# A change to a kernel

A Trainium2 kernel in raw Bass. Each change is traced through the code before it is run; then its result is given, and at the end why.

## The inputs

From the reference program:

~~~python
D_MODEL = 1024
BATCH = 1
SEQ = 256
DEPTH = 2
CTX_LEN = 256
GRID_W = 64
HEAD_DIM = 64
A_Q_HEADS = 6
A_KV_HEADS = 2
F_GROUPS = 4
F_GROUP_CH = 64
C_Q_HEADS = 6
C_KV_HEADS = 2
WINDOW = 128
Q_BLOCK = 128
ROPE_THETA = 10000.0
AXIS_ROT = HEAD_DIM // 2
D_FF = -(-8 * D_MODEL // (3 * 256)) * 256
NORM_EPS = 1e-6
NEG_INF = -1e30
Q_A_W = A_Q_HEADS * HEAD_DIM
KV_A_W = A_KV_HEADS * HEAD_DIM
F_W = F_GROUPS * F_GROUP_CH
Q_C_W = C_Q_HEADS * HEAD_DIM
KV_C_W = C_KV_HEADS * HEAD_DIM
IN_WIDTH = Q_A_W + 2 * KV_A_W + F_W + Q_C_W + 2 * KV_C_W
MIX_WIDTH = Q_A_W + F_W + Q_C_W
NEG_INF_2 = -1e30
FORCE_SCORE = 1e6
DA_HEADS = 4
DA_HEAD_DIM = 64
DA_V_DIM = 2 * DA_HEAD_DIM
SSM_HEADS = 8
SSM_HEAD_DIM = 64
SSM_D_INNER = SSM_HEADS * SSM_HEAD_DIM
SSM_GROUPS = 2
SSM_STATE = 128
SSM_CONV = 4
SSM_CHUNK = 256
SSM_CONV_CH = SSM_D_INNER + 2 * SSM_GROUPS * SSM_STATE
NSA_HEADS = 8
NSA_KV_GROUPS = 2
NSA_HEAD_DIM = 64
NSA_CMP_BLOCK = 32
NSA_CMP_STRIDE = 16
NSA_SEL_BLOCK = 64
def setup_inputs(seed=0):
    out = dict(first_inputs(seed))
    for name, value in second_inputs(seed + 1).items():
        if name != "x":
            out[name + "_2"] = value
    return out
def setup_inputs(seed=0):
    import zlib
    import numpy as np
    out = dict(_drawn_inputs(seed))
    spreads = {}
    factors = {'g_mix': 2.932,
     'q_norm': 2.96,
     'k_norm': 3.81,
     'sink': 64.0,
     'nsa_q_gain_2': 4.528,
     'nsa_k_gain_2': 5.41,
     'mla_cq_gain_2': 3.252,
     'mla_qn_gain_2': 3.255,
     'mla_qr_gain_2': 3.277,
     'mla_kn_gain_2': 3.705,
     'mla_kr_gain_2': 4.889}
    for name, (base, spread) in spreads.items():
        noise = np.random.default_rng([zlib.crc32(name.encode()), seed]).standard_normal(out[name].shape)
        drawn = base * np.exp(spread * noise) if base else spread * noise
        out[name] = jnp.asarray(drawn.astype(out[name].dtype))
    for name, factor in factors.items():
        out[name] = (out[name] * factor).astype(out[name].dtype)
    return out
~~~

## The kernel

This version passes the check below. Parts that the changes do not touch are left out, as marked.

~~~python
import math
import numpy as np
import concourse.bass as bass
from concourse import mybir
F32 = mybir.dt.float32
F32R = mybir.dt.float32r
U32 = mybir.dt.uint32
ALU = mybir.AluOpType
ACT = mybir.ActivationFunctionType
AX_X = mybir.AxisListType.X
P = 128
T = 256
NT = T // P
D = 1024
KT = D // P
HD = 64
F = 2816
FC = F // P
NE = 8
EPS = 1e-6
NEG = -1e30
RING = 4
SLOT = 3 * KT * P
PIECE = KT * P
PC = 256
A_COLS = 1536
O_COLS = 1752
SSM_H = 8
N_CMP = T // 16 - 1
LAM_INIT = 0.8 - 0.6 * math.exp(-0.3 * 0)
def pack(fields):
    at, where = 0, {}
# ... lines 33 to 38 left out
ROWS1, N_ROWS1 = pack([("q_norm", 2 * HD), ("k_norm", 2 * HD), ("sink", 12)])
ROWS2, N_ROWS2 = pack([("da_q", HD), ("da_k", HD), ("da_lam", 4 * HD), ("subln", 128), ("dt_bias", 8),
                       ("a_log", 8), ("ssm_d", 8), ("nsa_q", HD), ("nsa_k", 3 * HD),
                       ("cq", 256), ("ckv", 128), ("qn", 128), ("qr", HD), ("kn", 128), ("kr", HD)])
N_ROWS = max(N_ROWS1, N_ROWS2)
CON1, N_CON1 = pack([("window", NT * 2 * T), ("dft_seq", NT * 2 * T), ("dft_cos", P), ("dft_sin", P),
                     ("rope_c", NT * HD), ("rope_s", NT * HD)])
CON2, N_CON2 = pack([("causal", NT * T), ("tri", NT * T), ("tri_mask", NT * T), ("rope_c", NT * HD),
                     ("rope_s", NT * HD), ("cmp_c", HD), ("cmp_s", HD), ("cmp_mask", NT * N_CMP),
                     ("cmp_valid", NT * N_CMP), ("iota", P), ("cmp_rep", P), ("cmp_block", 8)])
# ... lines 49 to 51 left out
        self.sem, self.base = nc.alloc_semaphore(name), 0
    def __call__(self, n):
        return self.sem, self.base + n
    def passed(self, n):
        self.base += n
class Chain:
    def __init__(self, eng, steps):
        self.eng, self.steps = eng, steps
    def __call__(self, ins):
        ins.then_inc(self.steps.sem, 1)
        self.steps.passed(1)
        self.eng.wait_ge(*self.steps(0))
class Stream:
    def __init__(self, src, n, width):
        self.src, self.n, self.width = src, n, width
class Program:
    def __init__(self, nc, ap):
        self.nc, self.ap = nc, ap
        def sb(name, *shape):
            return nc.alloc_sbuf_tensor(name, [P, *shape], F32)
# ... lines 72 to 78 left out
        self.proj = sb("proj", NT, 2056)
# ... lines 80 to 82 left out
        self.big = sb("big", 24 * T)
        self.srcH = nc.alloc_sbuf_tensor("src_hi", [P, KT, T], F32R)
        self.srcL = nc.alloc_sbuf_tensor("src_lo", [P, KT, T], F32R)
        self.actH = nc.alloc_sbuf_tensor("act_hi", [P, T], F32R)
        self.actL = nc.alloc_sbuf_tensor("act_lo", [P, T], F32R)
        self.sideH = nc.alloc_sbuf_tensor("side_hi", [P, KT, NE], F32R)
        self.sideL = nc.alloc_sbuf_tensor("side_lo", [P, KT, NE], F32R)
        self.wH = nc.alloc_sbuf_tensor("w_hi", [P, 3, PIECE], F32R)
        self.wL = nc.alloc_sbuf_tensor("w_lo", [P, 3, PIECE], F32R)
        self.work = sb("work", 3072)
# ... lines 93 to 96 left out
        self.rows = sb("rows", N_ROWS)
        self.con = sb("con", N_CON)
        self.xn = self.big[:, 4096:6144].rearrange("p (t d) -> p t d", t=NT)
        self.ident = sb("ident", P)
# ... lines 101 to 107 left out
        self.small = sb("small", 256)
        self.neg_half = sb("neg_half", 4 * SSM_H)
        self.slot = sb("slot", NT, 2 * NE + 2)
        self.weight = sb("weight", NT, 2 * NE + 2)
        self.sums = self.small[:, 32:34]
        self.stat = sb("stat", 4, 4)
        self.side = sb("side", KT, NE)
# ... lines 115 to 121 stand in the diff
        self.dn_loaded = [Signal(nc, f"dn_loaded{i}") for i in range(RING)]
        self.rider_loaded = [Signal(nc, f"rider_loaded{i}") for i in range(2)]
# ... lines 124 to 128 left out
        self.meansq, self.rstd, self.roots = Signal(nc, "meansq_ready"), Signal(nc, "rstd_ready"), 0
# ... lines 130 to 132 left out
    def sig(self, name):
        if name not in self.names:
            self.names[name] = Signal(self.nc, name)
        return self.names[name]
    def con_at(self, where, name, *shape):
        a, b = where[name]
        v = self.con[:, a:b]
        return v if not shape else v.rearrange("p (a b) -> p a b", a=shape[0])
    def row(self, where, name, i=0, n=None):
        a, b = where[name]
        n = n or b - a
        return self.rows[:, a + i * n:a + i * n + n]
    def col(self, name, i=0, n=KT):
        a = COLS[name][0]
        return self.cols[:, a + i * n:a + i * n + n]
# ... lines 148 to 151 left out
        src = self.ap[stream.src]
        src = src[c] if isinstance(c, int) else src[bass.ds(c, 1)].rearrange("o p f -> (o p) f")
        sp.dma_start(self.ring[:, slot, 0:stream.width], src).then_inc(self.slot_loaded[slot].sem, 16)
    def load_sides(self, sp, slot, chunk):
        src = self.ap["moe"]
        src = src[chunk] if isinstance(chunk, int) else src[bass.ds(chunk, 1)].rearrange("o p f -> (o p) f")
        sp.dma_start(self.ring[:, slot, 0:2 * PIECE], src[:, 0:2 * PIECE]).then_inc(self.slot_loaded[slot].sem, 16)
    def load_down(self, sp, slot, chunk):
        src = self.ap["moe"]
        src = src[chunk] if isinstance(chunk, int) else src[bass.ds(chunk, 1)].rearrange("o p f -> (o p) f")
        sp.dma_start(self.ring[:, slot, 2 * PIECE:SLOT], src[:, 2 * PIECE:SLOT]).then_inc(self.dn_loaded[slot].sem, 16)
    def load_stream(self, sp, riders=()):
# ... lines 164 to 194 left out
    with p.nc.Block(no_gpsimd_drain=True) as block:
        @block.scalar
        def _(act):
            for dst, src in jobs:
                act.dma_start(dst, src).then_inc(done.sem, 16)
            act.wait_ge(*done(16 * len(jobs)))
        @block.vector
        def _(dve):
            chain = Chain(dve, p.sig("dve_chain"))
            chain(dve.memset(p.neg_half[:], -0.5))
    done.passed(16 * len(jobs))
def start_loads(p, act, loads):
    for dst, src in loads:
        act.dma_start(dst, src).then_inc(p.sig("small_loaded").sem, 16)
# ... lines 209 to 221 left out
    ready, kept, turned, added = rider_signals(p)
# ... lines 223 to 228 left out
        mm = pe.matmul(p.ps[6 + n % 2][j:j + 32, 0:PC], p.wide[:, k, :], w[:, k, :], start=k < 4, stop=k >= 4)
    mm.then_inc(ready.sem, 1)
def rider_keep(p, dve, n):
    ready, kept, turned, added = rider_signals(p)
# ... lines 233 to 235 left out
    ready, kept, turned, added = rider_signals(p)
    pe.wait_ge(kept.sem, n + 1)
    for i in range(2):
        mm = pe.matmul(p.ps[6 + n % 2][:, PC + 2 * i:PC + 2 * i + 2], p.part[:, n % 2, i * P:i * P + P], p.sums,
                       start=True, stop=True)
    mm.then_inc(turned.sem, 1)
def rider_add(p, dve, n):
    ready, kept, turned, added = rider_signals(p)
# ... lines 244 to 248 left out
def norm_scales(p, l, kinds):
    def after(chain, dve):
        added = p.sig("rider_added")
        dve.wait_ge(added.sem, p.riders_done)
        for i in kinds:
            for r in range(2):
                a = (8, 32)[i]
                chain(dve.scalar_tensor_tensor(out=p.scl[:, i, r, :], in0=p.mod[:, l, a:a + 8, r], scalar=1.0,
                                               in1=p.col(("g_mix", "g_ffn")[i], l), op0=ALU.add, op1=ALU.mult))
    return after
# ... lines 259 to 282 left out
    ready, kept_v, kept_a = p.sig("ada_chunk_ready"), p.sig("ada_kept_dve"), p.sig("ada_kept_act")
# ... lines 284 to 288 left out
    with nc.Block(no_gpsimd_drain=True) as block:
        @block.sync
        def _(sp):
            p.load_stream(sp)
        @block.scalar
        def _(act):
            act.activation(p.small[:, 16:32], cT, ACT.Exp, scale=-1.0).then_inc(silu_e.sem, 1)
            start_loads(p, act, loads)
            for c in range(1, n, 2):
                act.wait_ge(*ready(c + 1))
                act.activation(part[:, c * PC:c * PC + PC], p.ps[c % 4][:, 0:PC], ACT.Copy).then_inc(kept_a.sem, 1)
            end_loads(p, act, loads)
        @block.gpsimd
        def _(pool):
            pool.memset(p.ones[:, :], 1.0).then_inc(p.sig("ones_ready").sem, 1)
# ... lines 304 to 351 left out
def rsqrt(p, dve, st):
    p.meansq.passed(1)
    p.rstd.passed(1)
    dve.wait_ge(*p.rstd(0))
def rsqrts(p, pool, widths, parts=P):
    for w in widths:
        p.roots += 1
        pool.wait_ge(p.meansq.sem, p.roots)
        v = p.small[0:parts, 0:w]
        pool.tensor_tensor(v, v, p.neg_half[0:parts, 0:w], ALU.pow).then_inc(p.rstd.sem, 1)
def rstd_of(p, chain, dve, src, n, junk, out):
    heads = src.shape[1]
    sq = junk[:, 0:heads * n].rearrange("p (h d) -> p h d", h=heads)
# ... lines 365 to 368 left out
def norm_rows(p, chain, eng, src, gains, junk, on_pool=False):
    parts, tiles, heads, n = src.shape
    first = 224 if on_pool else 0
    st = p.small[:, first:first + tiles * heads]
    st3 = st.rearrange("p (t h) -> p t h", t=tiles)
    sq = junk[:, 0:tiles * heads * n].rearrange("p (t h d) -> p t h d", t=tiles, h=heads)
    chain(eng.tensor_tensor(sq, src, src, ALU.mult))
    if on_pool:
        half = n // 2
# ... lines 378 to 388 left out
    for a, k, gain in gains:
        v = src[:, :, a:a + k, :]
        chain(eng.tensor_tensor(v, v, gain.unsqueeze(1).unsqueeze(1).broadcast_to([parts, tiles, k, n]), ALU.mult))
def rope_rows(chain, eng, src, cos, sin, tmp):
    parts, tiles, heads, n = src.shape
    h, size = n // 2, tiles * heads * n
    a, b = [tmp[:, i * size:(i + 1) * size].rearrange("p (t h d) -> p t h d", t=tiles, h=heads) for i in range(2)]
    def wide(t):
        return t.unsqueeze(2).broadcast_to([parts, tiles, heads, t.shape[2]])
    eng.tensor_tensor(b[:, :, :, 0:h], src[:, :, :, h:n], wide(sin[:, :, 0:h]), ALU.mult)
    eng.tensor_tensor(b[:, :, :, h:n], src[:, :, :, 0:h], wide(sin[:, :, h:n]), ALU.mult)
    chain(eng.tensor_tensor(a, src, wide(cos), ALU.mult))
    chain(eng.tensor_tensor(src, a, b, ALU.add))
def heads_of(proj, a, n, d=HD):
    return proj[:, :, a:a + n * d].rearrange("p t (h d) -> p t h d", h=n)
def head_norm(p, chain, dve, src, gain, junk, stat):
    parts, heads, n = src.shape
    st = stat[:, 0:heads]
# ... lines 407 to 410 left out
    parts, heads, n = src.shape
# ... lines 412 to 420 left out
class Normed:
    def __init__(self, rows, scale, bias=None, banks=(4, 5, 6, 7), final=None):
        self.rows, self.scale, self.bias, self.banks, self.final = rows, scale, bias, banks, final
        self.order, self.ready = tuple(range(KT)), tuple(range(1, KT + 1))
        self.stats = 2 if final is not None else 1
# ... lines 426 to 431 left out
        self.ready = tuple(counts) + (() if mix is None else (len(groups) + 1, len(groups) + 2))
# ... lines 433 to 439 left out
    chain = Chain(dve, p.sig("dve_chain"))
    st, h = p.small[:, 0:NT], h_tiles(p)
    def root(n):
        chain(dve.tensor_tensor_reduce(out=p.work[:, 0:D], in0=f.rows[:, 0, :], in1=f.rows[:, 0, :], scale=1.0,
                                       scalar=0.0, op0=ALU.mult, op1=ALU.add, accum_out=st[:, 0:1]))
# ... lines 445 to 469 left out
def normed_act(p, act, f, split, loads=()):
# ... lines 471 to 520 left out
    for j, (sources, _) in enumerate(f.groups):
# ... lines 522 to 536 left out
def turned_act(p, act, f, split, loads=()):
# ... lines 538 to 542 left out
        bank, high, low = turned_tiles(p, f, j)
# ... lines 544 to 560 left out
        bank, high, low = turned_tiles(p, f, j)
# ... lines 562 to 587 left out
def src_alone(p, f, loads=()):
    front_begins(p, f)
    with p.nc.Block(no_gpsimd_drain=True) as block:
        @block.gpsimd
        def _(pool):
            rsqrts(p, pool, [NT] * f.stats)
        @block.vector
        def _(dve):
            normed_dve(p, dve, f, lambda q: None)
        @block.scalar
        def _(act):
            normed_act(p, act, f, lambda q: None, loads)
            end_loads(p, act, loads)
        @block.tensor
        def _(pe):
            normed_pe(p, pe, f)
    front_passed(p, f)
def turn(p, groups):
    turned, kept_v, kept_a = p.sig("group_turned"), p.sig("group_kept_dve"), p.sig("group_kept_act")
    n = len(groups)
    with p.nc.Block(no_gpsimd_drain=True) as block:
        @block.tensor
        def _(pe):
            for j, (sources, _) in enumerate(groups):
                if j >= 4:
                    pe.wait_ge(*(kept_a if j % 2 else kept_v)((j - 4) // 2 + 1))
                for i, s in enumerate(sources):
                    parts, w = s.shape
                    mm = pe.transpose(p.ps[j % 4][0:w, i * P:i * P + parts], s, p.ident[0:parts, 0:parts])
                mm.then_inc(turned.sem, 1)
        @block.vector
        def _(dve):
            for j in range(0, n, 2):
                sources, dst = groups[j]
                dve.wait_ge(*turned(j + 1))
                dve.tensor_copy(dst, p.ps[j % 4][0:sources[0].shape[1], 0:dst.shape[1]]).then_inc(kept_v.sem, 1)
        @block.scalar
        def _(act):
            for j in range(1, n, 2):
                sources, dst = groups[j]
                act.wait_ge(*turned(j + 1))
                act.activation(dst, p.ps[j % 4][0:sources[0].shape[1], 0:dst.shape[1]],
                               ACT.Copy).then_inc(kept_a.sem, 1)
# ... lines 631 to 633 left out
def products(pe, out, pairs, start, stop):
    n = len(pairs)
    for i, ((ah, al), (bh, bl)) in enumerate(pairs):
        pe.matmul(out, ah, bh, start=start and i == 0, stop=False, skip_group_check=True)
        pe.matmul(out, ah, bl, start=False, stop=False, skip_group_check=True)
        mm = pe.matmul(out, al, bh, start=False, stop=stop and i == n - 1, skip_group_check=True)
    return mm
def split_side_hi(p, act):
    act.activation(p.sideH[:], p.side[:], ACT.Copy).then_inc(p.sig("side_hi").sem, 1)
# ... lines 643 to 668 stand in the diff
    diag = p.work[:, 1024:2048]
    with nc.Block(no_gpsimd_drain=True) as block:
        @block.sync
        def _(sp):
            p.load_stream(sp, riders)
        @block.gpsimd
        def _(pool):
            if is_norm:
                rsqrts(p, pool, [NT] * front.stats)
            if beside is not None:
                beside(pool, taken)
# ... lines 680 to 700 left out
        def _(pe):
            (normed_pe if is_norm else turned_pe)(p, pe, front)
            def product(c, k, m, start, stop):
                b = (2 * c + k // 4) % 3
                wh, wl = [v[:, b, :].rearrange("p (k n) -> p k n", k=4)[:, k % 4, :] for v in (p.wH, p.wL)]
                ms = slice(m * P, m * P + P)
# ... lines 707 to 711 left out
            for i, k in enumerate(front.order):
                if k // 4 not in [j // 4 for j in front.order[:i]]:
                    pe.wait_ge(*p.w_lo[k // 4](1))
                pe.wait_ge(*src_ready(front.ready[i]))
# ... lines 716 to 721 left out
            pe.sem_inc(ready.sem, 1)
# ... lines 723 to 726 left out
            for q in range(2, 2 * n):
                c, h, b = q // 2, q % 2, q % 3
                pe.wait_ge(*p.w_lo[b](q // 3 + 1))
                if h == 0 and c >= pairs_of_banks:
                    pe.wait_ge(*taken(c - pairs_of_banks + 1))
                for m in range(2):
                    for k in range(4 * h, 4 * h + 4):
                        mm = product(c, k, m, k == 0, k == KT - 1)
                mm.then_inc(p.w_used[b].sem, 1)
# ... lines 736 to 749 stand in the diff
            def low(q):
                g, b = g0 + q // 2, q % 3
                dve.wait_ge(*p.w_hi[b](q // 3 + 1))
                ins = dve.tensor_tensor(p.wL[:, b, :], p.ring[:, g % RING, (q % 2) * PIECE:(q % 2 + 1) * PIECE],
                                        p.wH[:, b, :].bitcast(F32), ALU.subtract)
                ins.then_inc(p.w_lo[b].sem, 1)
                if q % 2:
                    dve.wait_ge(*p.w_lo[b](q // 3 + 1))
                    dve.sem_inc(p.slot_free.sem, 1)
# ... lines 759 to 763 left out
            for c in range(n):
# ... lines 765 to 767 left out
                dve.wait_ge(*ready(c + 1))
                if c == 0 and gate is not None:
                    dve.wait_ge(*p.sig("gate_spread")(2))
                for m in range(2):
                    bank = p.ps[2 * (c % pairs_of_banks) + m][:, 0:PC]
                    cut = slice(c * PC, c * PC + PC)
                    if c >= n_tok:
                        ins = dve.tensor_copy(out_feat[:, 2 * (c - n_tok) + m, :], bank)
                    elif residual is None:
                        w = min(PC, out.shape[2] - out_at[c])
                        ins = dve.tensor_copy(out[:, m, out_at[c]:out_at[c] + w], bank[:, 0:w])
                    elif gate is None:
                        ins = dve.tensor_tensor(residual[:, m, cut], residual[:, m, cut], bank, ALU.add)
                    else:
                        y = p.work[:, m * PC:m * PC + PC]
                        chain(dve.tensor_tensor(y, bank, p.gates[:, 0, cut], ALU.mult))
                        ins = dve.tensor_tensor(residual[:, m, cut], residual[:, m, cut], y, ALU.add)
                ins.then_inc(taken.sem, 1)
                if 2 * c + 5 < 2 * n:
                    low(2 * c + 5)
                for r in at.get(c - 1, ()):
                    rider_add(p, dve, r)
                for r in at.get(c, ()):
# ... lines 791 to 803 stand in the diff
    if split:
        p.sig("side_hi").passed(1)
        sided.passed(1)
# ... lines 807 to 812 left out
def ffn(p, front, residual, gate=None, loads=(), riders=(), after=None):
# ... lines 814 to 822 left out
    at = {}
# ... lines 824 to 829 left out
    def bank(c, kind):
        return p.ps[4 + c % 2][:, kind * T:kind * T + T]
    with nc.Block(no_gpsimd_drain=True) as block:
        @block.sync
        def _(sp):
            p.load_stream(sp, riders)
        @block.gpsimd
        def _(pool):
            rsqrts(p, pool, [NT])
        @block.scalar
        def _(act):
# ... lines 841 to 847 left out
            for c in range(1, n + 1):
# ... lines 849 to 854 left out
                act.activation(th[:, (c - 1) % 2, :], bank(c - 1, GATE), ACT.Tanh, scale=0.5).then_inc(th_ready.sem, 1)
# ... lines 856 to 954 left out
def attention(p, items):
# ... lines 956 to 959 left out
    S = p.work[:, 0:1024].rearrange("p (b n) -> p b n", b=2)
# ... lines 961 to 969 left out
    with p.nc.Block(no_gpsimd_drain=True) as block:
# ... lines 971 to 1032 left out
        def _(act):
            for i in range(n + 1):
                if i < n:
                    it, st = items[i], p.stat[:, i % 4, :]
                    act.wait_ge(*negmax(i + 1))
                    if it.get("sink") is not None:
                        act.activation(st[:, 3:4], it["sink"], ACT.Exp, bias=st[:, 1:2]).then_inc(sunk.sem, 1)
# ... lines 1040 to 1057 left out
def heads_to_T(src, first, count, dst, d=HD):
    groups = []
    for h in range(0, count, 2):
        hs = range(h, min(h + 2, count))
        groups.append(([src[:, t, first + a * d:first + a * d + d] for a in hs for t in range(NT)],
                       dst(h, len(hs))))
# ... lines 1064 to 1089 stand in the diff
    nb = 4 if x_tokens else 2
    n = nb * P
# ... lines 1092 to 1118 left out
        return sum(sink_of(i) is not None for i in range(u))
# ... lines 1120 to 1123 left out
    with p.nc.Block(no_gpsimd_drain=True) as block:
        @block.gpsimd
        def _(pool):
            for b in range(nb):
                src, t = token_rows(b)
                for g, a in enumerate((512, 1408)):
                    pool.tensor_copy(v1[:, b, 2 * g:2 * g + 2, 0:HD],
                                     src[:, t, a:a + 2 * HD].rearrange("p (k d) -> p k d", k=2)
                                     ).then_inc(v_kept.sem, 1)
            pool.memset(v1[:, 0:nb, :, HD:HD + 1], 1.0).then_inc(v_kept.sem, 1)
# ... lines 1134 to 1227 left out
        def _(dve):
            chain = Chain(dve, p.sig("dve_chain"))
            chain(dve.tensor_scalar(p.neg_sink[:, :], p.row(ROWS1, "sink"), -1.0, None, ALU.mult))
            def maxima(u):
# ... lines 1232 to 1242 left out
                else:
# ... lines 1244 to 1246 left out
                    dve.tensor_tensor(st[:, 4:6], st[:, 2:4], ns, ALU.subtract).then_inc(negmax.sem, 1)
            def keep(u):
# ... lines 1249 to 1257 left out
                dve.tensor_tensor(proj[:, t, q_at(m):q_at(m) + P].rearrange("p (h d) -> p h d", h=2), o[:, :, 0:HD],
                                  st[:, 6:8].unsqueeze(2).broadcast_to([P, 2, HD]), ALU.mult).then_inc(done.sem, 1)
# ... lines 1260 to 1270 left out
def block1(p, first_loads, second_loads, last_loads):
    x, ctx = p.x, p.ctx
    px = p.proj[:, :, 0:A_COLS]
    pc = p.projc[:]
    def riders(first, places):
        p.riders_done = first + len(places)
        return [(m, first + i) for i, m in enumerate(places)]
    def mod(l, kind, r):
        return p.mod[:, l, 8 * kind:8 * kind + 8, r]
# ... lines 1280 to 1293 stand in the diff
            loads=() if l == 0 else last_loads, riders=riders(16, range(2, 21, 2)) if l == 0 else ())
        if l == 0:
            block1_attention(p, pc, l, False)
            linear(p, block1_mix(pc), 4, residual=ctx, gate=mod(l, 2, 1), riders=riders(26, (0, 0, 2, 2)))
            ffn(p, Normed(ctx, p.scl[:, 1, 1, :], mod(l, 3, 1), banks=(0, 1, 2, 3)), ctx, mod(l, 5, 1),
                riders=riders(30, range(2, 21, 2)), after=norm_scales(p, 1, (0, 1)))
def da_heads(p):
    def beside(pool, taken):
        chain, junk = pool_chain(p, pool), p.big[:, 0:2048]
        for i, name in enumerate(("da_q", "da_k")):
            pool.wait_ge(*taken(2 * i + 2))
            v = heads_of(p.proj, 512 * i, 8)
            norm_rows(p, chain, pool, v, [(0, 8, p.row(ROWS2, name))], junk, True)
            rope_rows(chain, pool, v, p.con_at(CON2, "rope_c", NT), p.con_at(CON2, "rope_s", NT), junk)
    return beside
def diff_attention(p):
    nc = p.nc
    proj, big = p.proj, p.big
# ... lines 1312 to 1314 left out
    junk = big[:, 2048:3072].rearrange("p (u t n) -> p u t n", u=4, t=NT)
# ... lines 1316 to 1319 left out
    AT = (0, P, 3 * P)
# ... lines 1321 to 1332 left out
    with nc.Block(no_gpsimd_drain=True) as block:
# ... lines 1334 to 1516 left out
        self.ad, self.ncs, self.u, self.z, self.z2, self.acc, self.neg_a, self.ex = tiny
def mamba_steps(p):
    return Steps(p.small)
def mamba(p):
    nc = p.nc
    raw = p.projc[:].rearrange("p t c -> p (t c)")[:, 0:KT * T].rearrange("p (k t) -> p k t", k=KT)
    cv, big = p.oT, p.big
# ... lines 1524 to 1531 left out
    junk = big[:, 4096:5120].rearrange("p (t g n) -> p t g n", t=NT, g=2)
# ... lines 1533 to 1548 left out
    with nc.Block(no_gpsimd_drain=True) as block:
# ... lines 1550 to 1634 left out
        def _(pool):
            for t in range(NT):
                pool.wait_ge(*meaned(t + 1))
                v = square[:, 2 * t:2 * t + 2]
                pool.tensor_tensor(v, v, p.neg_half[:, 0:2], ALU.pow).then_inc(rooted.sem, 1)
        @block.vector
        def _(dve):
# ... lines 1642 to 1689 left out
            for t in range(NT):
                v = square[:, 2 * t:2 * t + 2]
                dve.wait_ge(*squared(2 * t + 2))
                dve.tensor_scalar(v, v, 1.0 / T, EPS, ALU.mult, ALU.add).then_inc(meaned.sem, 1)
            for t in range(NT):
                dve.wait_ge(*rooted(t + 1))
                for g in range(2):
                    v = y[:, t, g * T:g * T + T]
                    ins = dve.scalar_tensor_tensor(out=v, in0=v, scalar=square[:, 2 * t + g:2 * t + g + 1],
# ... lines 1699 to 1705 left out
def even_layer(p, loads):
    raw = p.projc[:].rearrange("p t c -> p (t c)")[:, 0:KT * T].rearrange("p (k t) -> p k t", k=KT)
    linear(p, Normed(p.x, p.col("ev_mix"), final=p.gates[:, 0, :]), 8, 4, out=p.proj[:, :, 0:2048], out_feat=raw,
           side=p.proj[:, :, 2048:2056], loads=loads, beside=da_heads(p), split=True)
    diff_attention(p)
    y = mamba(p)
    linear(p, Turned([(cut_rows(p.proj, 0, 2), 0), (cut_rows(p.proj, 2 * P, 2), 2), (cut_rows(y, 0, 2), 4),
                      (cut_rows(y, 2 * P, 2), 6)]), 4, residual=p.x)
    ffn(p, Normed(p.x, p.col("ev_ffn"), banks=(0, 1, 2, 3)), p.x)
# ... lines 1715 to 1727 stand in the diff
    flat_cut = big[:, 2048:2048 + 2 * 32 * N_CMP]
    qT = big[:, 0:1024].rearrange("p (m n) -> p m n", m=4)
# ... lines 1730 to 1749 left out
    AT = (0, P, 3 * P)
# ... lines 1751 to 1776 left out
    with nc.Block(no_gpsimd_drain=True) as block:
        @block.gpsimd
        def _(pool):
            for w in range(2):
                for b in range(2):
                    a = 896 + 256 * w
                    pool.tensor_copy(v1[:, b, w, :, 0:HD], proj[:, b, a:a + P].rearrange("p (g d) -> p g d", g=2)
                                     ).then_inc(v_kept.sem, 1)
            for b in range(2):
                pool.memset(v1[:, b, :, :, HD:HD + 1], 1.0).then_inc(v_kept.sem, 1)
            rsqrts(p, pool, [2], parts=N_CMP)
# ... lines 1788 to 2001 left out
                    chain(dve.tensor_tensor(keys, keys, p.row(ROWS2, "nsa_k", 0, HD)[0:N_CMP, :].unsqueeze(1)
                                            .broadcast_to([N_CMP, 2, HD]), ALU.mult))
# ... lines 2004 to 2073 left out
def mla(p, w_uq, w_ukv):
    nc = p.nc
    proj = p.proj
# ... lines 2077 to 2080 left out
    big = p.big
    cT = big[:, 5120:5888].rearrange("p (k t) -> p k t", k=3)
    with nc.Block(no_gpsimd_drain=True) as block:
        @block.gpsimd
        def _(pool):
            rsqrts(p, pool, [NT, NT, NT])
        @block.vector
        def _(dve):
            chain = Chain(dve, p.sig("dve_chain"))
            for a, n, name in ((1304, 256, "cq"), (1560, 128, "ckv"), (1688, 64, "kr")):
                norm_rows(p, chain, dve, heads_of(proj, a, 1, n), [(0, 1, p.row(ROWS2, name))], p.work[:])
            rope_rows(chain, dve, heads_of(proj, 1688, 1), p.con_at(CON2, "rope_c", NT), p.con_at(CON2, "rope_s", NT),
                      p.work[:])
# ... lines 2094 to 2102 left out
    with nc.Block(no_gpsimd_drain=True) as block:
        @block.gpsimd
        def _(pool):
            rsqrts(p, pool, [4 * NT, 4 * NT, 4 * NT])
        @block.tensor
        def _(pe):
            for j, (dst, pairs) in enumerate(jobs):
                for i, (a, b) in enumerate(pairs):
                    mm = pe.matmul(p.ps[j][:, 0:dst.shape[1]], a, b, start=i == 0, stop=i == len(pairs) - 1)
                mm.then_inc(up.sem, 1)
        @block.vector
        def _(dve):
            chain = Chain(dve, p.sig("dve_chain"))
            for j, (dst, _) in enumerate(jobs):
                dve.wait_ge(*up(j + 1))
                chain(dve.tensor_copy(dst, p.ps[j][:, 0:dst.shape[1]]))
            qh, kh = heads_of(q, 0, 4, 192), heads_of(kv, 0, 4, 256)
            norm_rows(p, chain, dve, qh[:, :, :, 0:128], [(0, 4, p.row(ROWS2, "qn"))], p.work[:])
            norm_rows(p, chain, dve, qh[:, :, :, 128:192], [(0, 4, p.row(ROWS2, "qr"))], p.work[:])
            rope_rows(chain, dve, qh[:, :, :, 128:192], p.con_at(CON2, "rope_c", NT), p.con_at(CON2, "rope_s", NT),
                      p.work[:])
            norm_rows(p, chain, dve, kh[:, :, :, 0:128], [(0, 4, p.row(ROWS2, "kn"))], p.work[:])
# ... lines 2125 to 2129 left out
    def tiles(src, a, w):
# ... lines 2131 to 2145 left out
    return o
def route(p, gain):
# ... lines 2148 to 2159 stand in the diff
        def _(pool):
            pool.tensor_tensor(p.xn, p.xn, gain.unsqueeze(1).broadcast_to([P, NT, D]),
# ... lines 2162 to 2168 stand in the diff
                    pe.matmul(p.ps[1][:, lt * NE:lt * NE + NE], tri[:, t, lt * P:lt * P + P], hot[:, t, :],
                              start=t == 0, stop=t == NT - 1)
            for t in range(NT):
                mm = pe.matmul(p.ps[1][:, 2 * NE:3 * NE], tri[:, 0, P:2 * P], hot[:, t, :], start=t == 0,
                               stop=t == NT - 1)
# ... lines 2174 to 2207 stand in the diff
            chain(dve.tensor_scalar(slot[:, :, 0:NE], slot[:, :, 0:NE], -1.0, None, ALU.add))
            chain(dve.tensor_scalar(slot[:, :, NE:2 * NE], slot[:, :, 0:NE], -float(P), None, ALU.add))
            most = p.small[:, 49:50]
            chain(dve.tensor_reduce(most, p.ps[1][:, 2 * NE:3 * NE], AX_X, ALU.max))
            chain(dve.tensor_scalar(most, most, float(P), 4.0, ALU.is_gt, ALU.mult))
            chain(dve.tensor_scalar(most, most, 4.0, None, ALU.add))
# ... lines 2214 to 2221 stand in the diff
    DOWN = 2
    xn = p.xn
    big, work = p.big, p.work
# ... lines 2225 to 2239 left out
    def at(signal, i, n):
# ... lines 2241 to 2261 left out
    with nc.Block(no_gpsimd_drain=True) as block:
        @block.sync
        def _(sp):
            pairs = sp.value_load(p.trip[0:1, 0:1], min_val=4, max_val=8)
            with sp.Fori(1, pairs * rounds) as rnd:
                for r in range(RING):
                    for half in range(2):
                        sp.wait_ge(p.w_lo[half].sem, rnd * RING + (p.w_lo[half].base + r - 3))
# ... lines 2270 to 2409 left out
        def _(dve):
# ... lines 2411 to 2435 left out
            def step(i, b, r, first, last):
                k = b * FC + r
                def lo(m, piece, kind):
                    wh, wl = [v[:, kind, :] for v in sets[m % 2]]
                    dve.wait_ge(*at(p.w_hi[kind], i, m + 1))
                    dve.tensor_tensor(wl, piece, wh.bitcast(F32), ALU.subtract).then_inc(p.w_lo[kind].sem, 1)
# ... lines 2442 to 2446 left out
                bank = p.ps[2 + m % 2]
                if there(r, 2, first):
                    dve.wait_ge(*at(th_ready, i, m + 1))
# ... lines 2450 to 2453 left out
                if there(r, 2, first):
                    dve.wait_ge(*at(half_ready, i, m + 1))
                    if not (first and r < 4):
                        dve.wait_ge(*at(a_turned, i, m - 1))
# ... lines 2458 to 2460 left out
                if there(r, 3, first):
                    ts = slice((m % 2) * P, (m % 2) * P + P)
                    dve.wait_ge(*at(act_hi, i, m + 1))
                    dve.tensor_tensor(p.actL[:, ts], p.ps[4][:, 0:P], p.actH[:, ts].bitcast(F32),
                                      ALU.subtract).then_inc(act_ready.sem, 1)
# ... lines 2466 to 2485 left out
def odd_layer(p):
    w1 = [v.rearrange("p a d -> p (a d)").rearrange("p (i j) -> p i j", i=32) for v in (p.gates[:], p.ctx[:])]
    free = p.oT[:].rearrange("p k t -> p (k t)")
# ... lines 2489 to 2495 stand in the diff
    o = mla(p, w_uq, w_ukv)
    linear(p, Turned([(cut_rows(p.proj, 0, 2), 0), (cut_rows(p.proj, 2 * P, 2), 2), (cut_rows(o, 0, 2), 4),
                      (cut_rows(o, 2 * P, 2), 6)]), 4, residual=p.x, split=True, loads=[(p.ctx[:, 0, :], p.ap["od_ffn"].broadcast_to([P, D]))])
    src_alone(p, Normed(p.x, p.col("od_ffn")))
    route(p, p.ctx[:, 0, :])
    moe(p)
def build(nc, ap, dbg=None, upto=None):
# ... lines 2503 to 2523 left out
    with nc.Block(no_gpsimd_drain=True) as block:
        @block.sync
        def _(sp):
            sp.dma_start(ap["out"].rearrange("(t p) d -> p t d", p=P), p.x[:]).then_inc(stored.sem, 16)
            sp.wait_ge(*stored(16))
# ... lines 2529 to 2544 left out
    row, colp = (q // 64).astype(f), (q % 64).astype(f)
# ... lines 2546 to 2582 left out
    heads = np.concatenate([np.arange(h * HD, h * HD + HD) for h in order])
# ... lines 2584 to 2648 left out
~~~

## The check

Each version is built for the chip and then run in the instruction-level simulator with its race detector on. The run must end, and the outputs must be finite and agree with the reference within bounds. A version can fail by a data race, a semaphore race, a deadlock, NaN or inf, wrong values, a read of memory that it has not written, or a refusal by the build. The simulator fills memory that was never written with NaN and refuses most reads of bytes that still belong to an earlier tile.

## Change 1, to the kernel above

~~~diff
--- before.py
+++ after.py
@@ -115,7 +115,7 @@
         self.att = sb("att", 4, 8)
         self.neg_sink = sb("neg_sink", 12)
         self.trip = nc.alloc_sbuf_tensor("trip", [P, 2], mybir.dt.int32)
-        self.idx = nc.alloc_sbuf_tensor("idx", [P, 8], U32)
+        self.idx = nc.alloc_sbuf_tensor("idx", [P, 2 * NE], U32)
         self.psum = nc.alloc_psum_tensor("bank", [P, 8, 512], F32)
         self.ps = [self.psum[:, i, :] for i in range(8)]
         self.slot_loaded = [Signal(nc, f"slot_loaded{i}") for i in range(RING)]
@@ -643,26 +643,34 @@
 def split_side_lo(p, dve):
     dve.wait_ge(*p.sig("side_hi")(1))
     dve.tensor_tensor(p.sideL[:], p.side[:], p.sideH[:].bitcast(F32), ALU.subtract).then_inc(p.sig("side_lo").sem, 1)
-def side_product(p, pe):
-    for m in range(NT):
-        ms = slice(m * P, m * P + P)
-        mm = products(pe, p.ps[0][:, m * NE:m * NE + NE],
-                      [((p.srcH[:, k, ms], p.srcL[:, k, ms]), (p.sideH[:, k, :], p.sideL[:, k, :]))
-                       for k in range(KT)], True, True)
-    return mm
+def side_product(p, pe, bank):
+    mm = products(pe, bank[0:NE, 0:T],
+                  [((p.sideH[:, k, :], p.sideL[:, k, :]), (p.srcH[:, k, :], p.srcL[:, k, :])) for k in range(KT)],
+                  True, True)
+    mm.then_inc(p.sig("side_ready").sem, 1)
+def side_keep(p, dve, bank):
+    dve.wait_ge(*p.sig("side_ready")(1))
+    dve.tensor_copy(p.work[0:NE, 2560:2560 + T], bank[0:NE, 0:T]).then_inc(p.sig("side_kept").sem, 1)
+def side_turn(p, pe, bank):
+    pe.wait_ge(*p.sig("side_kept")(1))
+    for t in range(NT):
+        mm = pe.transpose(bank[:, t * NE:t * NE + NE], p.work[0:NE, 2560 + t * P:2560 + t * P + P], p.ident[0:NE, 0:NE])
+    mm.then_inc(p.sig("side_turned").sem, 1)
+def side_passed(p):
+    for name in ("side_ready", "side_kept", "side_turned"):
+        p.sig(name).passed(1)
 def linear(p, front, n_tok, n_feat=0, out=None, out_feat=None, residual=None, gate=None, side=None,
            out_at=None, loads=(), front_loads=(), beside=None, split=False,
-           riders=(), after=None):
+           riders=(), after=None, inline=None):
     nc = p.nc
     ready, taken, src_ready = p.sig("chunk_ready"), p.sig("chunk_taken"), p.sig("src_ready")
     n, g0 = n_tok + n_feat, p.used
-    total = n + (1 if side is not None else 0)
     out_at = out_at or [c * PC for c in range(n_tok)]
     is_norm = isinstance(front, Normed)
     sided = p.sig("side_lo")
     split_at = min(3, n - 1)
     front_begins(p, front)
-    pairs_of_banks = 3 if riders or gate is not None else 4
+    pairs_of_banks = 3 if riders or gate is not None or side is not None else 4
     at = {}
     for m, r in riders:
         at.setdefault(m, []).append(r)
@@ -736,14 +744,15 @@
                 if h:
                     pe.wait_ge(*p.w_used[b](q // 3 + 1))
                     pe.sem_inc(ready.sem, 1)
+                    if side is not None and c == n - 3:
+                        pe.wait_ge(*sided(1))
+                        side_product(p, pe, p.ps[6])
+                    if side is not None and c == n - 2:
+                        side_turn(p, pe, p.ps[7])
                     for r in at.get(c - 1, ()):
                         rider_turn(p, pe, r)
                     for r in at.get(c, ()):
                         rider_product(p, pe, r)
-            if side is not None:
-                pe.wait_ge(*taken(n))
-                pe.wait_ge(*sided(1))
-                side_product(p, pe).then_inc(ready.sem, 1)
         @block.vector
         def _(dve):
             chain = Chain(dve, p.sig("dve_chain"))
@@ -791,13 +800,19 @@
                     rider_keep(p, dve, r)
                 if c == split_at and split:
                     split_side_lo(p, dve)
+                if side is not None and c == n - 3:
+                    side_keep(p, dve, p.ps[6])
+                if inline is not None:
+                    inline(dve, chain, c)
             if after is not None:
                 after(chain, dve)
             if side is not None:
-                dve.wait_ge(*ready(n + 1))
-                dve.tensor_copy(side, p.ps[0][:, 0:NT * NE].rearrange("p (m n) -> p m n", m=NT)).then_inc(taken.sem, 1)
-    ready.passed(total)
-    taken.passed(total)
+                dve.wait_ge(*p.sig("side_turned")(1))
+                dve.tensor_copy(side, p.ps[7][:, 0:NT * NE].rearrange("p (m n) -> p m n", m=NT))
+    ready.passed(n)
+    taken.passed(n)
+    if side is not None:
+        side_passed(p)
     front_passed(p, front)
     if gate is not None:
         spread_passed(p)
@@ -1064,26 +1079,52 @@
     return groups
 def pool_chain(p, pool):
     return Chain(pool, p.sig("pool_chain"))
-def x_heads1(p, proj, l):
+def square_sums(p, chain, dve, src, junk, st):
+    parts, tiles, heads, n = src.shape
+    sq = junk[:, 0:tiles * heads * n].rearrange("p (t h d) -> p t h d", t=tiles, h=heads)
+    chain(dve.tensor_tensor(sq, src, src, ALU.mult))
+    chain(dve.tensor_reduce(st.rearrange("p (t h) -> p t h", t=tiles), sq, AX_X, ALU.add))
+def mean_squares(p, dve, st, n):
+    dve.tensor_scalar(st, st, 1.0 / n, EPS, ALU.mult, ALU.add).then_inc(p.meansq.sem, 1)
+def scale_heads(chain, dve, src, st):
+    parts, tiles, heads, n = src.shape
+    chain(dve.tensor_tensor(src, src, st.rearrange("p (t h) -> p t h", t=tiles).unsqueeze(3)
+                            .broadcast_to([parts, tiles, heads, n]), ALU.mult))
+def gain_heads(chain, dve, src, gain):
+    parts, tiles, heads, n = src.shape
+    chain(dve.tensor_tensor(src, src, gain.unsqueeze(1).unsqueeze(1).broadcast_to([parts, tiles, heads, n]), ALU.mult))
+def x_heads1(p, proj, l, loads):
     def beside(pool, taken):
         chain, junk = pool_chain(p, pool), p.big[:, 0:2048]
-        norm_rows(p, chain, pool, heads_of(proj, 0, 8), [(0, 6, p.row(ROWS1, "q_norm", l, HD)),
-                                                         (6, 2, p.row(ROWS1, "k_norm", l, HD))], junk, True)
-        for a in (0, 896):
-            rope_rows(chain, pool, heads_of(proj, a, 8), p.con_at(CON1, "rope_c", NT), p.con_at(CON1, "rope_s", NT),
-                      junk)
+        if loads:
+            pool.wait_ge(*p.sig("small_loaded")(16 * len(loads)))
+        pool.wait_ge(*taken(2))
+        src = heads_of(proj, 0, 8)
+        norm_rows(p, chain, pool, src, [(0, 6, p.row(ROWS1, "q_norm", l, HD)), (6, 2, p.row(ROWS1, "k_norm", l, HD))],
+                  junk, True)
+        rope_rows(chain, pool, src, p.con_at(CON1, "rope_c", NT), p.con_at(CON1, "rope_s", NT), junk)
+    return beside
+def x_turns1(p, proj, queries):
+    def beside(pool, taken):
+        rope_rows(pool_chain(p, pool), pool, heads_of(proj, 896, 8), p.con_at(CON1, "rope_c", NT),
+                  p.con_at(CON1, "rope_s", NT), p.big[:, 0:2048])
+        rsqrts(p, pool, [16 if queries else 4])
     return beside
 def ctx_heads1(p, proj, l, queries):
-    gains = [(0, 6, p.row(ROWS1, "q_norm", l, HD)), (6, 2, p.row(ROWS1, "k_norm", l, HD))]
     src = heads_of(proj, 0, 8) if queries else heads_of(proj, 6 * HD, 2)
-    with p.nc.Block(no_gpsimd_drain=True) as block:
-        @block.gpsimd
-        def _(pool):
-            rsqrts(p, pool, [16 if queries else 4])
-        @block.vector
-        def _(dve):
-            norm_rows(p, Chain(dve, p.sig("dve_chain")), dve, src,
-                      gains if queries else [(0, 2, gains[1][2])], p.work[:])
+    st = p.small[:, 0:16 if queries else 4]
+    first = 1 if queries else 0
+    def inline(dve, chain, c):
+        if c == first:
+            square_sums(p, chain, dve, src, p.work[:, 0:1024], st)
+            mean_squares(p, dve, st, HD)
+        if c == first + 1:
+            rsqrt(p, dve, st)
+            scale_heads(chain, dve, src, st)
+            if queries:
+                gain_heads(chain, dve, src[:, :, 0:6, :], p.row(ROWS1, "q_norm", l, HD))
+            gain_heads(chain, dve, src[:, :, src.shape[2] - 2:, :], p.row(ROWS1, "k_norm", l, HD))
+    return inline
 def cut_rows(rows, a, n):
     return [rows[:, t, a + i * P:a + i * P + P] for i in range(n) for t in range(NT)]
 def block1_attention(p, proj, l, x_tokens):
@@ -1280,14 +1321,14 @@
     adaln(p, first_loads)
     for l in range(2):
         linear(p, Normed(x, p.scl[:, 0, 0, :], mod(l, 0, 0)), 6, out=px, loads=second_loads if l == 0 else (),
-               riders=riders(0, (0, 0, 2, 2, 4, 4)) if l == 0 else ())
+               beside=x_heads1(p, px, l, second_loads if l == 0 else ()), riders=riders(0, (0, 0, 2, 2, 4, 4)) if l == 0 else ())
         ctx_src = Normed(ctx, p.scl[:, 0, 1, :], mod(l, 0, 1))
         if l == 0:
-            linear(p, ctx_src, 6, out=pc, beside=x_heads1(p, px, l), riders=riders(6, (0, 0, 2, 2, 4, 4)),
-                   after=norm_scales(p, l, (1,)))
+            linear(p, ctx_src, 6, out=pc, beside=x_turns1(p, px, True), riders=riders(6, (0, 0, 2, 2, 4, 4)),
+                   after=norm_scales(p, l, (1,)), inline=ctx_heads1(p, pc, l, True))
         else:
-            linear(p, ctx_src, 3, out=pc, out_at=[256, 512, 1280], beside=x_heads1(p, px, l))
-        ctx_heads1(p, pc, l, l == 0)
+            linear(p, ctx_src, 3, out=pc, out_at=[256, 512, 1280], beside=x_turns1(p, px, False),
+                   inline=ctx_heads1(p, pc, l, False))
         block1_attention(p, px, l, True)
         linear(p, block1_mix(px), 4, residual=x, gate=mod(l, 2, 0), riders=riders(12, (0, 0, 2, 2)) if l == 0 else ())
         ffn(p, Normed(x, p.scl[:, 1, 0, :], mod(l, 3, 0), banks=(0, 1, 2, 3)), x, mod(l, 5, 0),
@@ -1715,13 +1756,27 @@
 def nsa_heads(p):
     def beside(pool, taken):
         chain, junk = pool_chain(p, pool), p.big[:, 0:2048]
-        for a, n, gain, chunks in ((0, 8, p.row(ROWS2, "nsa_q"), 2), (768, 2, p.row(ROWS2, "nsa_k", 1, HD), 4),
-                                   (1024, 2, p.row(ROWS2, "nsa_k", 2, HD), 5)):
-            pool.wait_ge(*taken(chunks))
-            v = heads_of(p.proj, a, n)
-            norm_rows(p, chain, pool, v, [(0, n, gain)], junk, True)
-            rope_rows(chain, pool, v, p.con_at(CON2, "rope_c", NT), p.con_at(CON2, "rope_s", NT), junk)
+        pool.wait_ge(*taken(2))
+        v = heads_of(p.proj, 0, 8)
+        norm_rows(p, chain, pool, v, [(0, 8, p.row(ROWS2, "nsa_q"))], junk, True)
+        rsqrts(p, pool, [8])
+        rope_rows(chain, pool, v, p.con_at(CON2, "rope_c", NT), p.con_at(CON2, "rope_s", NT), junk)
     return beside
+def nsa_keys(p):
+    keys = [heads_of(p.proj, 768 + 256 * w, 2) for w in range(2)]
+    st = p.small[:, 0:8]
+    def inline(dve, chain, c):
+        if c in (3, 4):
+            square_sums(p, chain, dve, keys[c - 3], p.work[:, 0:256], st[:, 4 * (c - 3):4 * (c - 3) + 4])
+        if c == 4:
+            mean_squares(p, dve, st, HD)
+        if c == 5:
+            rsqrt(p, dve, st)
+            for w in range(2):
+                scale_heads(chain, dve, keys[w], st[:, 4 * w:4 * w + 4])
+                gain_heads(chain, dve, keys[w], p.row(ROWS2, "nsa_k", 1 + w, HD))
+                rope_rows(chain, dve, keys[w], p.con_at(CON2, "rope_c", NT), p.con_at(CON2, "rope_s", NT), p.work[:, 512:1024])
+    return inline
 def nsa(p, w1, w2):
     nc = p.nc
     proj, big = p.proj, p.big
@@ -2148,12 +2203,17 @@
     nc = p.nc
     slot, weight = p.slot, p.weight
     logits = p.small[:, 0:16].rearrange("p (t e) -> p t e", t=NT)
-    top = p.small[:, 16:24]
-    idx = p.small[:, 24:32]
+    top = p.small[:, 16:32].rearrange("p (t e) -> p t e", t=NT)
+    at = p.small[:, 32:36].rearrange("p (t c) -> p t c", t=NT)
+    found = p.idx[:, :].rearrange("p (t e) -> p t e", t=NT)
+    less, share = p.small[:, 48:50], p.small[:, 50:52]
+    best, rest = p.small[:, 52:54], p.small[:, 54:56]
     hot = p.small[:, 64:80].rearrange("p (t e) -> p t e", t=NT)
+    first = p.small[:, 80:96].rearrange("p (t e) -> p t e", t=NT)
+    second = p.small[:, 96:112].rearrange("p (t e) -> p t e", t=NT)
     iota = p.con_at(CON2, "iota")[:, 0:NE]
     tri = p.con_at(CON2, "tri", NT)
-    logit, diff, ex, chosen, counted, routed = (p.sig("logits"), p.sig("top_diff"), p.sig("top_exp"),
+    diff, ex, chosen, counted, routed = (p.sig("top_diff"), p.sig("top_exp"),
                                                 p.sig("tokens_chosen"), p.sig("tokens_counted"), p.sig("routed"))
     with nc.Block(no_gpsimd_drain=True) as block:
         @block.gpsimd
@@ -2162,7 +2222,8 @@
                                ALU.mult).then_inc(p.sig("gained").sem, 1)
         @block.tensor
         def _(pe):
-            side_product(p, pe).then_inc(logit.sem, 1)
+            side_product(p, pe, p.ps[0])
+            side_turn(p, pe, p.ps[2])
             pe.wait_ge(*chosen(1))
             for lt in range(NT):
                 for t in range(NT):
@@ -2174,34 +2235,37 @@
             mm.then_inc(counted.sem, 1)
         @block.scalar
         def _(act):
-            for t in range(NT):
-                act.wait_ge(*diff(t + 1))
-                act.activation(p.small[:, 49:50], p.small[:, 48:49], ACT.Exp).then_inc(ex.sem, 1)
+            act.wait_ge(*diff(1))
+            act.activation(share, less, ACT.Exp).then_inc(ex.sem, 1)
         @block.vector
         def _(dve):
             chain = Chain(dve, p.sig("dve_chain"))
             chain(dve.memset(slot[:], -1.0))
             chain(dve.memset(weight[:], 0.0))
-            dve.wait_ge(*logit(1))
-            chain(dve.tensor_copy(logits, p.ps[0][:, 0:16].rearrange("p (t e) -> p t e", t=NT)))
+            side_keep(p, dve, p.ps[0])
+            dve.wait_ge(*p.sig("side_turned")(1))
+            chain(dve.tensor_copy(logits, p.ps[2][:, 0:16].rearrange("p (t e) -> p t e", t=NT)))
             for t in range(NT):
-                chain(dve.max(top, logits[:, t, :]))
-                chain(dve.max_index(p.idx[:, :], top, logits[:, t, :]))
-                chain(dve.tensor_copy(idx, p.idx[:, :]))
-                dve.tensor_tensor(p.small[:, 48:49], top[:, 1:2], top[:, 0:1], ALU.subtract).then_inc(diff.sem, 1)
-                first, second = p.small[:, 52:60], p.small[:, 80:88]
-                chain(dve.tensor_scalar(first, iota, idx[:, 0:1], None, ALU.is_equal))
-                chain(dve.tensor_scalar(second, iota, idx[:, 1:2], None, ALU.is_equal))
-                chain(dve.tensor_tensor(hot[:, t, :], first, second, ALU.add))
-                dve.wait_ge(*ex(t + 1))
-                chain(dve.tensor_scalar(p.small[:, 50:51], p.small[:, 49:50], 1.0, None, ALU.add))
-                chain(dve.reciprocal(p.small[:, 50:51], p.small[:, 50:51]))
-                chain(dve.tensor_tensor(p.small[:, 51:52], p.small[:, 50:51], p.small[:, 49:50], ALU.mult))
-                chain(dve.tensor_scalar(first, first, p.small[:, 50:51], None, ALU.mult))
-                chain(dve.tensor_scalar(second, second, p.small[:, 51:52], None, ALU.mult))
-                for half in range(2):
-                    chain(dve.tensor_tensor(weight[:, t, half * NE:half * NE + NE], first, second, ALU.add))
-            dve.sem_inc(chosen.sem, 1)
+                ins = dve.max(top[:, t, :], logits[:, t, :])
+            chain(ins)
+            dve.tensor_tensor(less, top[:, :, 1], top[:, :, 0], ALU.subtract).then_inc(diff.sem, 1)
+            for t in range(NT):
+                ins = dve.max_index(found[:, t, :], top[:, t, :], logits[:, t, :])
+            chain(ins)
+            chain(dve.tensor_copy(at, found[:, :, 0:2]))
+            lanes = iota.unsqueeze(1).broadcast_to([P, NT, NE])
+            dve.tensor_tensor(first, lanes, at[:, :, 0:1].broadcast_to([P, NT, NE]), ALU.is_equal)
+            chain(dve.tensor_tensor(second, lanes, at[:, :, 1:2].broadcast_to([P, NT, NE]), ALU.is_equal))
+            dve.tensor_tensor(hot, first, second, ALU.add).then_inc(chosen.sem, 1)
+            dve.wait_ge(*ex(1))
+            chain(dve.tensor_scalar(best, share, 1.0, None, ALU.add))
+            chain(dve.reciprocal(best, best))
+            chain(dve.tensor_tensor(rest, best, share, ALU.mult))
+            chain(dve.tensor_tensor(first, first, best.unsqueeze(2).broadcast_to([P, NT, NE]), ALU.mult))
+            chain(dve.tensor_tensor(second, second, rest.unsqueeze(2).broadcast_to([P, NT, NE]), ALU.mult))
+            for half in range(2):
+                ins = dve.tensor_tensor(weight[:, :, half * NE:half * NE + NE], first, second, ALU.add)
+            chain(ins)
             dve.wait_ge(*counted(1))
             cum = p.ps[1][:, 0:16].rearrange("p (t e) -> p t e", t=NT)
             chain(dve.tensor_tensor(slot[:, :, 0:NE], cum, hot[:], ALU.mult))
@@ -2214,8 +2278,9 @@
             chain(dve.tensor_copy(p.trip[:, 0:1], most))
             chain(dve.tensor_scalar(most, most, -3.0, None, ALU.add))
             dve.tensor_copy(p.trip[:, 1:2], most).then_inc(routed.sem, 1)
-    for s, k in ((logit, 1), (diff, 2), (ex, 2), (chosen, 1), (counted, 1), (routed, 1)):
+    for s, k in ((diff, 1), (ex, 1), (chosen, 1), (counted, 1), (routed, 1)):
         s.passed(k)
+    side_passed(p)
 def moe(p):
     nc = p.nc
     g0 = p.used
@@ -2489,7 +2554,7 @@
     w2 = free[:, 1536:1664].rearrange("p (k j) -> p k j", k=2)
     w_uq = free[:, 0:1536].rearrange("p (k c) -> p k c", k=2)
     w_ukv = p.projc[:].rearrange("p t c -> p (t c)")[:, 2048:3072]
-    linear(p, Normed(p.x, p.col("od_mix")), 7, out=p.proj[:, :, 0:O_COLS], beside=nsa_heads(p), loads=[
+    linear(p, Normed(p.x, p.col("od_mix")), 7, out=p.proj[:, :, 0:O_COLS], beside=nsa_heads(p), inline=nsa_keys(p), loads=[
                    (w1[0], p.ap["cmp_w1"][:, 0]), (w1[1], p.ap["cmp_w1"][:, 1]), (w2, p.ap["cmp_w2"]),
                    (w_uq, p.ap["w_uq"]), (w_ukv, p.ap["w_ukv"]), (p.side[:], p.ap["router"])])
     nsa(p, w1, w2)
~~~

### Trace

1. Hunks in order.
 - `idx` grows from 8 to 2*NE = 16 words.
 - `side_product` now writes `bank[0:8, 0:256]`. `side_keep` copies it to `work[0:8, 2560:2816]`, and `side_turn` transposes it back to `[128, 8]` per tile. Three new signals are `side_ready`, `side_kept`, `side_turned`.
 - `linear`: the tail side step and its `taken(n)` wait go, the hooks at c = n-3 and n-2 use banks 6 and 7, `pairs_of_banks` becomes 3 with a side, and `inline` is added.
 - `square_sums`, `mean_squares`, `scale_heads`, `gain_heads` are new. `x_heads1` is split into `x_heads1` and `x_turns1`, and `ctx_heads1` becomes an inline.
 - `block1` calls are rewired.
 - `nsa_heads` is cut to the queries and `nsa_keys` runs on DVE.
 - `route` handles both tiles at once, with new `small` ranges.

2. Side product shapes. The stationary operand is `sideH[:, k, :]`, [128, 8], and the moving one is `srcH[:, k, :]`, [128, 256]. The output is [8, 256] fp32, 1 KiB of one 2 KiB bank. Both operands are F32R as before. `side_turn` takes [8, 128] with `ident[0:8, 0:8]` and writes [128, 8] at columns 0 and 8. The second transpose may clear bits of the bank, but the Trainium skill's PSUM page says clearing touches bits and not data, and nothing accumulates. The final view `ps[7][:, 0:16]` as (m n) matches the layout.

3. Banks with the side. Only `even_layer` passes `side`; n = 12. With three pairs, chunks use banks 0 to 5. Could bank 6 or 7 still be read by the front (`banks` default 4..7)? The first chunk's products wait on `src_ready(front.ready[i])` for every k, so the front's evacuation is over long before c = 9. Gate or rider calls already used three pairs with the same loop, and the DVE index is `2 * (c % pairs_of_banks) + m`. The PE's bank line in `product` is left out.

4. Does the side hook deadlock? At c = 9 PE waits `sided(1)`, which DVE raises at c = split_at = 3. PE increments `ready` to 10 before issuing the side product, so DVE c = 9 can proceed, run `low(23)`, then `side_keep`. `low(23)` needs `w_hi[2]` for q = 23, whose buffer is released by `w_used[2]` of q = 20. PE runs q = 20 at c = 10, h = 0, before `side_turn` (after q = 21), and needs only `taken(8)` there. Low(20) and low(21) belong to iterations before DVE c = 9; low(21) is c = 8. PE then waits `side_kept(1)`, DVE gets there, and there is no cycle.

5. Work bytes. `work[2560:2816]` lies inside 3072. `diag` is 1024:2048, and the Pool's beside uses `big[0:2048]`. A front that used the upper part would have ended by c = 9. `side_ready`, `side_kept`, `side_turned` each get one increment per use and one `passed` after tracing.

6. The final side copy has lost its increment and there is no wait on it inside the block. Its reader is Pool's first instruction in `diff_attention`, in the next block. DVE executes it in its queue and the Block closes after; only the Pool drain is switched off by `no_gpsimd_drain`. The closing code of Block is not printed, and the order rests on it.

7. `x_heads1`. Heads 0..7 are columns 0:512, chunks 0 and 1, so `taken(2)` is right. For l = 0 the rows may still be arriving from `second_loads`: `small_loaded(16 * len(loads))` waits for the full sum, and all increments are needed, so no partial count passes. The gpsimd block is traced before the scalar one, so the base is not yet moved by `end_loads`. For l = 1 the tables are already in. Pool stats sit at `small[224:240]`. `sums` is 32:34. Scratch `big[0:2048]` is clear of `xn` at 4096. The same scratch already ran beside riders in the context call.

8. `x_turns1` ropes columns 896:1408 of px, complete since the previous block, and then runs `rsqrts`. Does the root count match? Front: one `meansq`, one `rstd`. Inline: one each, `roots` +1. Widths are 16 = 2*8 with queries and 4 = 2*2 without, equal to the `st` widths. The rope last step is chained before the pow, and `rsqrt` on DVE waits for `rstd`.

9. `ctx_heads1` with queries: at c = 1 columns 0:512 are written, junk `work[0:1024]` is exactly 2*8*64, and the front's own use of it is over since `ready(2)` was met. At c = 2 DVE waits for the root. Pool in that block waits on nothing later from DVE. Is the RAW on the bank copies ordered? The copies carry `taken` but DVE does not wait on it itself. The preceding `low(2 * c + 5)` at c = 1 is q = 7, odd, and contains a wait on `w_lo` of an instruction issued after the copies. DVE is strict FIFO, and the skill's VectorE page says an intervening DVE op or a semaphore removes the stale read.

10. Without queries n = 3: chunk 0 lands at 256:512 and heads lie at 384:512, so c = 0 suffices. `low(5)` runs since 5 < 6, with its wait. The root is consumed at c = 1, inside the loop. `src[:, :, 0:]` gets the key gain.

11. `nsa_keys`: columns 768:896 are in chunk 3 and 1024:1152 in chunk 4. n = 7; `low(11)` and `low(13)` precede at c = 3 and 4 (13 < 14). Stats are 4 + 4 in `small[0:8]`, root width 8. Rope scratch is 2*256 words in `work[512:1024]`. Pool holds proj 0:512 and DVE the keys, disjoint. Pool waits `meansq` after c = 4 and DVE waits `rstd` at c = 5; neither waits backward.

12. `route`. Ranges: logits 0:16, top 16:32, at 32:36, less 48:50, share 50:52, best 52:54, rest 54:56, hot 64:80, first 80:96, second 96:112. `at` covers `sums`, whose riders ended in block1. `most` at 49 overlaps `less`, but DVE has waited `ex(1)`. `sideL` was made in the mla-side `linear` with `split=True`.

13. Unchained pairs in `route`: `max` t = 0 then t = 1, with a chain on the last; `max_index` likewise; `first` then `second` chained; the `weight` halves likewise. Each reader follows a completed later instruction, the form `rope_rows` uses. `less` is unchained but its reader on ACT waits `diff(1)`. `hot` increments `chosen` and PE waits on it; DVE's later read comes after `counted(1)`, which follows from it. Counts of one for `diff` and `ex` match `passed`. `found[:, :, 0:2]` to `at` is a u32 to fp32 copy, [P, 2, 2] both sides.

14. Banks in `route`: logits 0, turned 2, counts 1. DVE reads bank 0 after `side_ready` and bank 2 after `side_turned`; bank 1 is written only after `chosen`. No bank is shared at one time. `idx` adds 32 bytes per partition.

15. Weighing: no certain fault was found. The riskiest new access is the DVE inline read of freshly copied head columns, closed by the `w_lo` wait in `low` ahead of it; next is the Pool's early use of tables, closed by the `small_loaded` wait. Remaining doubt lies in the left-out lines of `linear` and Block. The forecast is a pass.

Verdict before the run: it passes the check (chance of passing: 77 in 100).

### Result

The version passed the check. It also gave the right result on a Trainium2 chip.

## Why change 1 passed

A near version failed with a data race:

~~~text
RaceCondition: Single-core race (core 0)
READ(rows) without proper synchronization with prior op WRITE(rows) that updates small_loaded to 112, but this READ only waited on small_loaded >= 48. The prior op is SDMA packets on HWDGE queue of Activation (qActDynamicHW) engines 0,1,2,3,4,5,6,7,8,9,10,11,12,13,14,15 (#6 on engine 0).
Prior Instruction I-379 : ACT DMACopy out=[dt.float32@rows_set:[[1560, 128], [1, 268]]] in=[dt.float32@in_rows1_set:[[0, 128], [1, 268]]] queue=qActDynamicHW mode=Copy oob_is_err=True cce_op=AluOpType.bypass single_packet=False ant_dge_precooked=True  update:S[small_loaded]+=16
[cut]
~~~

From that version to this one:

~~~diff
--- before.py
+++ after.py
@@ -1094,7 +1094,9 @@
     parts, tiles, heads, n = src.shape
     chain(dve.tensor_tensor(src, src, gain.unsqueeze(1).unsqueeze(1).broadcast_to([parts, tiles, heads, n]), ALU.mult))
-def x_heads1(p, proj, l):
+def x_heads1(p, proj, l, loads):
     def beside(pool, taken):
         chain, junk = pool_chain(p, pool), p.big[:, 0:2048]
+        if loads:
+            pool.wait_ge(*p.sig("small_loaded")(16 * len(loads)))
         pool.wait_ge(*taken(2))
         src = heads_of(proj, 0, 8)
@@ -1320,5 +1322,5 @@
     for l in range(2):
         linear(p, Normed(x, p.scl[:, 0, 0, :], mod(l, 0, 0)), 6, out=px, loads=second_loads if l == 0 else (),
-               beside=x_heads1(p, px, l), riders=riders(0, (0, 0, 2, 2, 4, 4)) if l == 0 else ())
+               beside=x_heads1(p, px, l, second_loads if l == 0 else ()), riders=riders(0, (0, 0, 2, 2, 4, 4)) if l == 0 else ())
         ctx_src = Normed(ctx, p.scl[:, 0, 1, :], mod(l, 0, 1))
         if l == 0:
~~~

The place most easily broken is the moved Pool work. `x_heads1` now runs beside the very `linear` that carries `second_loads`, and `norm_rows` reads `p.row(ROWS1, "q_norm", l, HD)` while ACT-issued DMAs fill `rows`. `taken(2)` orders only the projection chunks.

The closing line is `pool.wait_ge(*p.sig("small_loaded")(16 * len(loads)))`.

The near version lacked it. Its message names a `READ(rows)` that had waited only on `small_loaded >= 48`, against an ACT DMA of 268 words per partition (128 + 128 + 12, the `ROWS1` pack) that brings the semaphore to 112. The reader's instruction is cut; likely it is the Pool gain multiply, since only `x_heads1` differs.

The kernel before the change called `x_heads1` from the context `linear`, one call after the one with `loads=second_loads`, so the loads were finished.

The deciding rule shows in the message: the read must be ordered after the DMA's completion, here by a wait that takes in its increment to 112. The Trainium skill's DMA page adds that intermediate counts tell nothing of which bytes landed; the new line waits for the full sum of the group. For `l == 1` `loads` is empty and no wait is needed.

The trace in hindsight. The forecast was right. Step 7 decided it: it asked whether the `ROWS1` rows and tables may still be arriving, and closed that with the full-sum `small_loaded` wait, exactly what separates the near version. 

Steps 3, 4, 5, 6 and 7 lean partly on left-out lines: PE's bank in `product`, the place of `low(20)`, the upper part of `work`, the reader of `side` in `diff_attention` and the closing of Block, and where `end_loads` moves the base. The simulator pass settles those doubts for the checker, and the chip gave the right result too. It does not explain the mechanism in the unseen lines.

To carry over. When engine work is moved into an earlier block that also starts loads, list every constant it reads and check for a wait on the full count of those loads; a wait for the computed operand does not by itself cover them.
